# A change to a kernel

A Trainium2 kernel in raw Bass. Each change is traced through the code before it is run; then its result is given, and at the end why.

## The inputs

From the reference program:

~~~python
D_MODEL = 1024
BATCH = 1
SEQ = 512
DEPTH = 1
CHUNK = 64
Q_BLOCK = 128
DSA_WIDTH = D_MODEL // 2
DSA_HEAD_DIM = 64
DSA_HEADS = DSA_WIDTH // DSA_HEAD_DIM
IDX_HEADS = 8
IDX_DIM = 64
TOPK_MAX = 256
HG_WIDTH = D_MODEL - DSA_WIDTH
HG_DK = 128
HG_HEADS = HG_WIDTH // HG_DK
HG_DV = HG_WIDTH // HG_HEADS
D_FF = ((8 * D_MODEL // 3 + 255) // 256) * 256
ALPHA = (2.0 * DEPTH) ** 0.25
BETA = (8.0 * DEPTH) ** -0.25
LN_EPS = 1e-5
RMS_EPS = 1e-6
SPLIT_SIZES = (DSA_WIDTH, DSA_WIDTH, DSA_WIDTH, IDX_HEADS * IDX_DIM, IDX_DIM, IDX_HEADS,
               HG_HEADS * HG_DK, HG_HEADS * HG_DK, HG_WIDTH, HG_WIDTH)
D_PROJ = sum(SPLIT_SIZES)
kernel_name = "hybrid_dsa_hgrn2_deepnorm_block"
_drawn_inputs = setup_inputs
def setup_inputs(seed: int = 0) -> dict:
    key = jax.random.key(seed)
    keys = jax.random.split(key, 16)
    f32 = jnp.float32
    x = jax.random.normal(keys[0], (BATCH, SEQ, D_MODEL), f32)
    col_scale = []
    for j, s in enumerate(SPLIT_SIZES):
        col_scale.append(jnp.full((s,), BETA if j in (2, 8) else 1.0, f32))
    col_scale = jnp.concatenate(col_scale)
    w_in = jax.random.normal(keys[1], (DEPTH, D_MODEL, D_PROJ), f32) * (D_MODEL ** -0.5) * col_scale
    w_out = jax.random.normal(keys[2], (DEPTH, D_MODEL, D_MODEL), f32) * (D_MODEL ** -0.5) * BETA
    hg_lb_logits = 0.1 * jax.random.normal(keys[3], (DEPTH + 1, HG_HEADS * HG_DK), f32)
    hg_norm_g = 1.0 + 0.02 * jax.random.normal(keys[4], (DEPTH, HG_WIDTH), f32)
    ln1_g = 1.0 + 0.02 * jax.random.normal(keys[5], (DEPTH, D_MODEL), f32)
    ln1_b = 0.02 * jax.random.normal(keys[6], (DEPTH, D_MODEL), f32)
    w_gate = jax.random.normal(keys[7], (DEPTH, D_MODEL, D_FF), f32) * (D_MODEL ** -0.5) * BETA
    w_up = jax.random.normal(keys[8], (DEPTH, D_MODEL, D_FF), f32) * (D_MODEL ** -0.5) * BETA
    w_down = jax.random.normal(keys[9], (DEPTH, D_FF, D_MODEL), f32) * (D_FF ** -0.5) * BETA
    ln2_g = 1.0 + 0.02 * jax.random.normal(keys[10], (DEPTH, D_MODEL), f32)
    ln2_b = 0.02 * jax.random.normal(keys[11], (DEPTH, D_MODEL), f32)
    return {"x": x, "w_in": w_in, "w_out": w_out, "hg_lb_logits": hg_lb_logits,
            "hg_norm_g": hg_norm_g, "ln1_g": ln1_g, "ln1_b": ln1_b, "w_gate": w_gate,
            "w_up": w_up, "w_down": w_down, "ln2_g": ln2_g, "ln2_b": ln2_b}
def setup_inputs(seed=0):
    import zlib
    import numpy as np
    out = dict(_drawn_inputs(seed))
    spreads = {}
    factors = {'hg_lb_logits': 3.249,
     'hg_norm_g': 8.0,
     'ln1_g': 2.694,
     'ln1_b': 2.732,
     'ln2_g': 2.921,
     'ln2_b': 2.83}
    for name, (base, spread) in spreads.items():
        noise = np.random.default_rng([zlib.crc32(name.encode()), seed]).standard_normal(out[name].shape)
        drawn = base * np.exp(spread * noise) if base else spread * noise
        out[name] = __import__('jax').numpy.asarray(drawn.astype(out[name].dtype))
    for name, factor in factors.items():
        out[name] = (out[name] * factor).astype(out[name].dtype)
    return out
~~~

## The kernel

This version passes the check below. Parts that the changes do not touch are left out, as marked.

~~~python
from contextlib import ExitStack
import concourse.bass as bass
from concourse import mybir
F32 = mybir.dt.float32
F32R = mybir.dt.float32r
I32 = mybir.dt.int32
ALU = mybir.AluOpType
ACT = mybir.ActivationFunctionType
P = 128
SEQ, D = 512, 1024
TILES = SEQ // P
KT = D // P
HEADS, DH = 8, 64
TOPK = 128
HG = 4
CH = 64
NCH = SEQ // CH
FF = 2816
FT = FF // P
ALPHA = 2.0 ** 0.25
LN_EPS, RMS_EPS = 1e-5, 1e-6
IDX_SCALE = (64 ** -0.5) * (8 ** -0.5)
NEG = -3.0e38
TAKEN = -3.4e38
FAR = -1.0e30
LEVELS = [32, 16, 8, 4, 2, 1]
IN_SLABS = [("iq", 1536, 256), ("iq", 1792, 256), ("ik", 2048, 72),
# ... lines 28 to 31 left out
N_IN = len(IN_SLABS)
OUT_SLABS = [(4, 0), (0, 0), (4, 1), (0, 1)]
W0 = N_IN
G0 = W0 + len(OUT_SLABS)
NPAIR = FT // 2
D0 = G0 + 2 * NPAIR
DOWN_ROWS = [(half, f) for half in range(2) for f in range(FT)]
NDOWN = len(DOWN_ROWS) // 4
UNITS = [(n, u, kind) for n, (kind, _, w) in enumerate(IN_SLABS) for u in range(2 if w == 256 else 1)]
NU = len(UNITS)
FIRST = {kind: min(j for j, v in enumerate(UNITS) if v[2] == kind) for _, _, kind in UNITS}
INDEX_AT = FIRST["hf"] + 1
TURN_TILES = (3, 2, 1)
SELECT_STEPS = [(r, op, i) for r in range(TOPK // 8) for op in ("max", "take") for i in TURN_TILES]
SELECT_A_UNIT = 4
DIAG_AT = 14
LEVEL_AT = [15 + 2 * l for l in range(len(LEVELS))]
KD_AT = 29
U_AT = [31, 32]
STEPS = HEADS * TILES
NPROB = 5
def build(nc, x, w_in, w_out, hg_lb_logits, hg_norm_g, ln1_g, ln1_b, w_gate, w_up, w_down,
          ln2_g, ln2_b, out):
    x_d = x.rearrange("a (i p) d -> p (a i) d", p=P)
    out_d = out.rearrange("a (i p) d -> p (a i) d", p=P)
    win_d = w_in.rearrange("a (k p) n -> p (a k) n", p=P)
    wout_d = w_out.rearrange("a (k p) n -> p (a k) n", p=P)
    gate_d = w_gate.rearrange("a (k p) n -> p (a k) n", p=P)
    up_d = w_up.rearrange("a (k p) n -> p (a k) n", p=P)
    down_d = w_down.rearrange("a (f p) n -> p (a f) n", p=P)
    with ExitStack() as ctx:
        def sem(name):
            return ctx.enter_context(nc.semaphore(name))
        top = [16512]
        def at(name, shape, dt, offset):
            return nc.alloc_sbuf_tensor_at(name, shape, dt, offset=offset)
        def keep(name, shape, dt=F32):
            size = 4
            for s in shape[1:]:
                size *= s
            t = at(name, shape, dt, top[0])
            top[0] += (size + 31) // 32 * 32
            assert top[0] <= 229344, (name, top[0])
            return t
        ctx.enter_context(nc.sbuf_tensor("arena", [P, 52000], F32))
        ident = keep("ident", [P, P])
        mean_w = keep("mean_w", [P, P])
# ... lines 79 to 93 left out
        rinv = keep("rinv", [P, STEPS])
# ... lines 95 to 100 left out
        eps_rms = keep("eps_rms", [P, 1])
# ... lines 102 to 106 left out
        zone = top[0]
# ... lines 108 to 111 left out
        GT = keep("GT", [P, HG, SEQ])
        kkT = keep("kkT", [P, HG, SEQ])
        hgT = keep("hgT", [P, HG, SEQ])
        AT = keep("AT", [P, HG * TILES, P])
        kdN = keep("kdN", [P, HG * TILES, P])
        sq = keep("sq", [P, HG, SEQ])
        qT = keep("qT", [P, 4, SEQ])
        kT = keep("kT", [P, 4, SEQ])
# ... lines 120 to 124 left out
        probs = keep("probs", [P, NPROB, SEQ])
        o = zone + 16384
        iqT = at("iqT", [P, 4, SEQ], F32, o)
        ikT = at("ikT", [P, SEQ], F32, o + 8192)
        rel = at("rel", [P, 2, SEQ], F32, o + 10240)
        iwT = at("iwT", [P, SEQ], F32, o + 14336)
        state = at("state", [P, HG, NCH - 1, P], F32, o)
        probsT = at("probsT", [P, 2, TILES, SEQ], F32, zone + 32768)
        oT = at("oT", [P, HG, SEQ], F32, zone + 65536)
        vtmp = at("vtmp", [P, 2, SEQ], F32, zone + 73728)
        x_in = at("x_in", [P, TILES, D], F32, zone + 81920)
        x1 = at("x1", [P, TILES, D], F32, zone)
        g1 = at("g1", [P, D], F32, o)
        b1 = at("b1", [P, D], F32, o + 4096)
        g2 = at("g2", [P, D], F32, o + 8192)
# ... lines 140 to 148 left out
        ps = ctx.enter_context(nc.psum_tensor("ps", [P, 8, 512], F32))
# ... lines 150 to 156 left out
        unit_done, unit_out = sem("unit_done"), sem("unit_out")
        vturn, vturn_out = sem("vturn"), sem("vturn_out")
        iw_turned, iw_ready = sem("iw_turned"), sem("iw_ready")
        idx_done, rel_done, acc_done = sem("idx_done"), sem("rel_done"), sem("acc_done")
        topk_step, mask_ready = sem("topk_step"), sem("mask_ready")
        qk_done, biased, masked = sem("qk_done"), sem("biased"), sem("masked")
        exp_done, rinv_done, normed = sem("exp_done"), sem("rinv_done"), sem("normed")
        pT_done, pT_out = sem("pT_done"), sem("pT_out")
        pv_done, a_hi_done, a_lo_done = sem("pv_done"), sem("a_hi_done"), sem("a_lo_done")
        lb_step, lb_exp = sem("lb_step"), sem("lb_exp")
        f_done, kk_done, ln_done, G_done = sem("f_done"), sem("kk_done"), sem("ln_done"), sem("G_done")
        hg_scaled = sem("hg_scaled")
        A_clear, A_step = sem("A_clear"), sem("A_step")
# ... lines 170 to 175 left out
        o_ps, o_out, sq_done, ms_ps, rms_ln, rms_done = (
            sem(s) for s in ("o_ps", "o_out", "sq_done", "ms_ps", "rms_ln", "rms_done"))
# ... lines 178 to 188 left out
        def size_of(n):
            return KT * IN_SLABS[n][2] if n < N_IN else 2048
        def wait_used(eng, n):
            if n < N_IN:
                eng.wait_ge(unit_done, sum(1 for m, _, _ in UNITS if m <= n))
            elif n < G0 - 1:
                eng.wait_ge(out_used, n - W0 + 1)
            elif n < G0:
                eng.wait_ge(mix_done, TILES)
            elif n < D0:
                eng.wait_ge(ff_ps, 2 * (n - G0) + 2)
            else:
                eng.wait_ge(down_used, n - D0 + 1)
        def sc(i):
            return score[:, SC0[i]:SC0[i] + P * (i + 1)]
        def runs(q):
            half, f = DOWN_ROWS[4 * q]
            a = min(4, FT - f)
            return [((0, a), (f, f + a))] + ([((a, 4), (0, 4 - a))] if a < 4 else [])
        @block.sync
        def _(sp):
            def load(n, parts):
                if n >= 2:
                    sp.wait_ge(lo_done, n - 1)
                for dst, src in parts:
                    sp.dma_start(dst, src).then_inc(raw_loaded[n % 2], 16)
            def load_in(n):
                _, c, w = IN_SLABS[n]
                load(n, [(raw[:, n % 2, 0:KT * w].rearrange("p (k n) -> p k n", k=KT), win_d[:, :, c:c + w])])
            def load_out(q):
                k0, half = OUT_SLABS[q]
                load(W0 + q, [(raw[:, (W0 + q) % 2, :].rearrange("p (k n) -> p k n", k=4),
                               wout_d[:, k0:k0 + 4, half * 512:half * 512 + 512])])
# ... lines 222 to 226 left out
            load_out(1)
            sp.wait_ge(o_ps, HG)
            for i in range(TILES):
                sp.dma_start(x1[:, i, :], x_d[:, i, :]).then_inc(x1_loaded[i], 16)
# ... lines 231 to 252 left out
        def _(pe):
            mm, turn = nc.tensor.matmul, nc.tensor.transpose
            def three(o, a_hi, a_lo, b_hi, b_lo, first, end):
                mm(o, a_hi, b_hi, start=first, stop=False)
                mm(o, a_hi, b_lo, start=False, stop=False)
                return mm(o, a_lo, b_hi, start=False, stop=end)
# ... lines 259 to 269 left out
            def product(o, slab, u, m, w, end_sem, wait_x=None):
                for kt in range(KT):
                    if wait_x is not None:
                        pe.wait_ge(wait_x, kt + 1)
                    c = kt * w + u * P
                    last = three(o, w_hi[:, slab, c:c + m], w_lo[:, slab, c:c + m], xT_hi[:, kt, :], xT_lo[:, kt, :],
                                 kt == 0, kt == KT - 1)
                last.then_inc(end_sem, 1)
            def unit(j):
                n, u, kind = UNITS[j]
                w = IN_SLABS[n][2]
                m = min(w, P)
                if u == 0:
                    pe.wait_ge(lo_done, n + 1)
                if j >= 2:
                    pe.wait_ge(unit_out, j - 1)
                product(ps[0:m, j % 2, :], n % 2, u, m, w, unit_done, xT_lo_done if j == 0 else None)
            def turn_v(t):
                pe.wait_ge(unit_out, (FIRST["hi"] + t if t < 4 else FIRST["dv"] + t - 4) + 1)
                if t >= 2:
                    pe.wait_ge(vturn_out, t - 1)
                for i in range(TILES):
                    last = turn(ps[:, 4 + t % 2, i * P:(i + 1) * P], vtmp[:, t % 2, i * P:(i + 1) * P], ident[:])
                last.then_inc(vturn, 1)
            def index():
                pe.wait_ge(unit_out, FIRST["ik"] + 1)
                for i in range(TILES):
                    last = turn(ps[:, 4, i * 8:i * 8 + 8], iwT[0:8, i * P:(i + 1) * P], ident[0:8, 0:8])
                last.then_inc(iw_turned, 1)
                for j in range(HEADS * len(TURN_TILES)):
                    h, i = j // 3, TURN_TILES[j % 3]
                    a = 64 * (h % 2)
                    if j >= 2:
                        pe.wait_ge(rel_done, j - 1)
                    mm(ps[:, 2 + j % 2, 0:P * (i + 1)], iqT[a:a + 64, h // 2, i * P:(i + 1) * P],
                       ikT[a:a + 64, 0:P * (i + 1)], start=True, stop=True).then_inc(idx_done, 1)
            def pair(t, p):
                return t[:, p // 4, (p % 4) * P:(p % 4 + 1) * P]
            def diagonal():
                pe.wait_ge(unit_out, FIRST["hq"] + HG)
                pe.wait_ge(kk_done, HG)
                pe.wait_ge(rel_done, HEADS * len(TURN_TILES))
                for p in range(HG * TILES):
                    bank = (6, 7, 2, 3)[p // 4]
                    last = mm(ps[:, bank, (p % 4) * P:(p % 4 + 1) * P], pair(kkT, p), pair(hqT, p),
                              start=(p % 4 == 0), stop=(p % 4 == 3), skip_group_check=True)
                    if p % 4 == 3:
                        last.then_inc(diag_ps, 1)
            def level(l):
                m = LEVELS[l]
                pe.wait_ge(lev_mul, 2 * (l + 1))
                pe.wait_ge(A_step, 4 + 2 * l)
                for p in range(HG * TILES):
                    X = pair(E1 if l % 2 else E0, p)
                    second = X.rearrange("p (b t) -> p b t", t=2 * m)[:, :, m:2 * m]
                    o = ps[:, 2 + p // 8, (p % 8) * CH:(p % 8 + 1) * CH].rearrange("p (b t) -> p b t", t=m)
                    last = mm(o, X, second, start=(p % 8 == 0), stop=(p % 8 == 7), skip_group_check=True)
                    if p % 8 == 7:
                        last.then_inc(lev_ps, 1)
            def turn_kd():
                pe.wait_ge(kd_mul, 1)
                pe.wait_ge(A_step, 4 + 2 * len(LEVELS))
                for p in range(HG * TILES):
                    bank = (6, 7, 2, 3)[p // 4]
                    last = turn(ps[:, bank, (p % 4) * P:(p % 4 + 1) * P], pair(kkT, p), ident[:])
                    if p % 4 == 3:
                        last.then_inc(kd_ps, 1)
            def chunk_sums(h0):
                pe.wait_ge(kd_out, HG)
                if h0:
                    pe.wait_ge(state_step, 2 * (NCH - 1))
                pe.wait_ge(vturn_out, HG)
                for h in (h0, h0 + 1):
                    for c in range(NCH - 1):
                        b, f = CH * (c % 2), (c // 2) * P
                        last = mm(ps[:, (2, 6)[h % 2] + c % 2, f:f + P], kdN[b:b + CH, 4 * h + c // 2, :],
                                  hvN[b:b + CH, c // 2, h * P:(h + 1) * P], start=(c < 2), stop=(c >= NCH - 3),
                                  skip_group_check=True)
                last.then_inc(U_ps, 1)
            def outputs():
                pe.wait_ge(qg_mul, 1)
                pe.wait_ge(vturn_out, 2 * HG)
                pe.wait_ge(state_step, 4 * (NCH - 1))
                for h in range(HG):
                    bank = 4 + h
                    for p in range(TILES):
                        mm(ps[:, bank, p * P:(p + 1) * P], hvN[:, p, h * P:(h + 1) * P], AT[:, 4 * h + p, :],
                           start=(p == 0), stop=False, skip_group_check=True)
                    for c in range(1, NCH):
                        last = mm(ps[:, bank, c * CH:(c + 1) * CH], state[:, h, c - 1, :], hqT[:, h, c * CH:(c + 1) * CH],
                                  start=False, stop=(c == NCH - 1), skip_group_check=True)
                    last.then_inc(o_ps, 1)
            for j in range(NU):
                unit(j)
# ... lines 364 to 371 left out
                if j in LEVEL_AT:
                    level(LEVEL_AT.index(j))
                if j == KD_AT:
                    turn_kd()
                if j in U_AT:
                    chunk_sums(2 * U_AT.index(j))
            turn_v(2 * HG - 1)
            outputs()
            pe.wait_ge(unit_out, NU)
            for h in range(HG):
                pe.wait_ge(sq_done, h + 1)
                mm(ps[:, h, :], mean_w[:], sq[:, h, :], start=True, stop=True).then_inc(ms_ps, 1)
            def qk(a):
                h, i = a // 4, a % 4
                b = 64 * (h % 2)
                if a == 0:
                    pe.wait_ge(sq_done, HG)
                    pe.wait_ge(o_out, HG)
                if a >= 2:
                    pe.wait_ge(biased, a - 1)
                mm(ps[:, 4 + a % 2, 0:P * (i + 1)], qT[b:b + 64, h // 2, i * P:(i + 1) * P],
                   kT[b:b + 64, h // 2, 0:P * (i + 1)], start=True, stop=True).then_inc(qk_done, 1)
            def turn_p(a):
                i = a % 4
                pe.wait_ge(normed, a + 1)
                if a >= 2:
                    pe.wait_ge(pT_out, a - 1)
                for j in range(i + 1):
                    last = turn(ps[:, 6 + a % 2, j * P:(j + 1) * P], probs[:, a % NPROB, j * P:(j + 1) * P], ident[:])
                last.then_inc(pT_done, 1)
            def pv(h):
                pe.wait_ge(pT_out, 4 * h + 4)
                g, b = h // 2, 64 * (h % 2)
                if h == 0:
                    pe.wait_ge(rms_ln, HG)
                if h >= 4:
                    pe.wait_ge(a_lo_done, g - 1)
                for j in range(TILES):
                    last = mm(ps[b:b + 64, 2 + g % 2, j * P:SEQ], vN[:, j, h * DH:(h + 1) * DH],
                              probsT[:, h % 2, j, j * P:SEQ], start=(j == 0), stop=(j == TILES - 1))
                last.then_inc(pv_done, 1)
            for s in range(STEPS + 7):
                if s < STEPS:
                    qk(s)
                if 0 <= s - 3 < STEPS:
                    turn_p(s - 3)
                if s - 8 >= 0 and (s - 8) % 4 == 0 and (s - 8) // 4 < HEADS - 1:
                    pv((s - 8) // 4)
            def mix(q):
                n = W0 + q
                k0, half = OUT_SLABS[q]
                pe.wait_ge(lo_done, n + 1)
                order = [(kk, i) for kk in range(4) for i in range(TILES)]
                if q == 3:
                    order = [(kk, i) for i in range(TILES) for kk in range(4)]
                for kk, i in order:
                    c, r = slice(i * P, (i + 1) * P), slice(kk * 512, (kk + 1) * 512)
                    last = three(ps[:, (4 if half == 0 else 0) + i, :], xT_hi[:, k0 + kk, c], xT_lo[:, k0 + kk, c],
                                 w_hi[:, n % 2, r], w_lo[:, n % 2, r], k0 == 4 and kk == 0, k0 == 0 and kk == 3)
                    if q == 1 and kk == 3 and i < TILES - 1 or q == 3 and kk == 3:
                        last.then_inc(mix_half if q == 1 else mix_done, 1)
                if q < 3:
                    last.then_inc(out_used, 1)
            pe.wait_ge(pT_out, STEPS)
            pe.wait_ge(r_lo, HG)
            mix(0)
            pv(HEADS - 1)
            pe.wait_ge(a_lo_done, 4)
            for q in (1, 2, 3):
                mix(q)
            for i in range(TILES):
                pe.wait_ge(ln_norm, i + 1)
                for kt in range(4):
                    last = turn(ps[:, 4 + kt, i * P:(i + 1) * P], x1n[:, i, kt * P:(kt + 1) * P], ident[:])
# ... lines 446 to 482 left out
        def _(act):
            def cp(o, i, scale=1.0):
                return nc.scalar.activation(o, i, ACT.Copy, scale=scale)
            arrived = [0, 0]
            def split_hi(n):
                arrived[n % 2] += 32 if (n >= D0 and DOWN_ROWS[4 * (n - D0)][1] + 4 > FT) else 16
                act.wait_ge(raw_loaded[n % 2], arrived[n % 2])
                if n >= 2:
                    wait_used(act, n - 2)
                size = size_of(n)
                cp(w_hi[:, n % 2, 0:size], raw[:, n % 2, 0:size]).then_inc(hi_done, 1)
            act.dma_start(small[0:8, :], hg_lb_logits.rearrange("l (h k) -> (l h) k", k=P)).then_inc(small_loaded, 16)
            act.dma_start(small[8:12, :], hg_norm_g.rearrange("a (h v) -> (a h) v", v=P)).then_inc(small_loaded, 16)
# ... lines 496 to 499 left out
            for kt in range(KT):
                act.wait_ge(xT_ps, kt + 1)
                cp(xT_hi[:, kt, :], ps[:, 4 + kt % 4, :]).then_inc(xT_hi_done, 1)
                if kt == 3:
                    split_hi(0)
            split_hi(1)
            def out_of(j):
# ... lines 507 to 525 left out
                elif kind == "hg":
                    nc.scalar.activation(hgT[:, g, :], src, ACT.Silu).then_inc(unit_out, 1)
                elif kind == "dk":
                    cp(kT[:, g, :], src).then_inc(unit_out, 1)
                else:
                    cp(qT[:, g, :], src, DH ** -0.5).then_inc(unit_out, 1)
            def turned_v(t):
                act.wait_ge(vturn, t + 1)
                dst, g = (hvN, t) if t < HG else (vN, t - HG)
                cp(dst[:, :, g * P:(g + 1) * P], ps[:, 4 + t % 2, :].rearrange("p (i f) -> p i f", i=TILES)
                   ).then_inc(vturn_out, 1)
            def relus():
                act.wait_ge(iw_turned, 1)
                cp(iw_n[:].rearrange("p i h -> p (i h)"), ps[:, 4, 0:32], IDX_SCALE).then_inc(iw_ready, 1)
                for j in range(HEADS * len(TURN_TILES)):
                    i = TURN_TILES[j % 3]
                    act.wait_ge(idx_done, j + 1)
                    if j >= 2:
                        act.wait_ge(acc_done, j - 1)
                    nc.scalar.activation(rel[:, j % 2, 0:P * (i + 1)], ps[:, 2 + j % 2, 0:P * (i + 1)],
                                         ACT.Relu).then_inc(rel_done, 1)
            def level_exp(l):
                e = E1 if l % 2 else E0
                act.wait_ge(lev_sub, 2 * (l + 1))
                nc.scalar.activation(e[:], e[:], ACT.Exp).then_inc(lev_exp, 1)
            def late_exps(part):
                if part == 0:
                    nc.scalar.activation(chunk_decay[:], GT[:].rearrange("p h (c t) -> p h c t", t=CH)[:, :, :, CH - 1],
                                         ACT.Exp).then_inc(cd_exp, 1)
                    act.wait_ge(kd_sub, 1)
                    nc.scalar.activation(E0[:], E0[:], ACT.Exp).then_inc(kd_exp, 1)
                else:
                    act.wait_ge(lev_ps, 2 * len(LEVELS))
                    nc.scalar.activation(E1[:], GT[:], ACT.Exp).then_inc(qg_exp, 1)
            def kd_turned():
                for h in range(HG):
                    act.wait_ge(kd_ps, h + 1)
                    cp(kdN[:, 4 * h:4 * h + 4, :], ps[:, (6, 7, 2, 3)[h], :].rearrange("p (a k) -> p a k", k=P)
                       ).then_inc(kd_out, 1)
            for j in range(NU):
# ... lines 566 to 573 left out
                if j == FIRST["hq"]:
                    for g in range(HG):
                        act.wait_ge(kk_done, g + 1)
                        nc.scalar.activation(GT[:, g, :], GT[:, g, :], ACT.Ln).then_inc(ln_done, 1)
                if j == INDEX_AT:
                    relus()
# ... lines 580 to 587 left out
            turned_v(2 * HG - 1)
            for h in range(HG):
                act.wait_ge(o_ps, h + 1)
                if h == 0:
                    act.wait_ge(vturn_out, 2 * HG)
                nc.scalar.activation(sq[:, h, :], ps[:, 4 + h, :], ACT.Square).then_inc(sq_done, 1)
                cp(oT[:, h, :], ps[:, 4 + h, :]).then_inc(o_out, 1)
            for h in range(HG):
                act.wait_ge(ms_ps, h + 1)
                nc.scalar.activation(sq[:, h, :], ps[:, h, :], ACT.Ln, bias=eps_rms[:, 0:1]).then_inc(rms_ln, 1)
                act.wait_ge(rms_ln, h + 1)
                nc.scalar.activation(sq[:, h, :], sq[:, h, :], ACT.Exp, scale=-0.5).then_inc(rms_done, 1)
            def exps(a):
                i = a % 4
                pr = probs[:, a % NPROB, 0:P * (i + 1)]
                act.wait_ge(masked, a + 1)
                nc.scalar.activation(pr, pr, ACT.Exp, bias=nmax[:, a:a + 1], scale=-1.0,
                                     accum_out=rsum[:, a:a + 1]).then_inc(exp_done, 1)
            def turned_p(a):
                h, i = a // 4, a % 4
                act.wait_ge(pT_done, a + 1)
                if a == 0:
                    act.wait_ge(qg_exp, 1)
                if h >= 2 and i == 0:
                    act.wait_ge(pv_done, h - 1)
                cp(probsT[:, h % 2, 0:i + 1, i * P:(i + 1) * P],
                   ps[:, 6 + a % 2, 0:P * (i + 1)].rearrange("p (j q) -> p j q", q=P)).then_inc(pT_out, 1)
            def a_high(g):
                act.wait_ge(pv_done, 2 * g + 2)
                cp(xT_hi[:, g, :], ps[:, 2 + g % 2, :]).then_inc(a_hi_done, 1)
            def r_high(h):
                act.wait_ge(r_b, h + 1)
                cp(xT_hi[:, 4 + h, :], hgT[:, h, :]).then_inc(r_hi, 1)
            for s in range(STEPS + 4):
                if s < STEPS:
                    exps(s)
                if s >= 4:
                    turned_p(s - 4)
                if s in (8, 9, 10, 11):
                    r_high(s - 8)
                if s - 16 in (0, 8, 16):
                    a_high((s - 16) // 8)
            a_high(3)
            split_hi(W0 + 2)
            split_hi(W0 + 3)
            split_hi(G0)
            def root(s, i):
                k = s * TILES + i
                act.wait_ge(ln_step, 2 * k + 2)
                nc.scalar.activation(spread[:, k:k + 1], moments[:, k, 1:2], ACT.Ln, bias=eps_ln[:, 0:1]).then_inc(ln_log, 1)
                act.wait_ge(ln_log, k + 1)
                nc.scalar.activation(spread[:, k:k + 1], spread[:, k:k + 1], ACT.Exp, scale=-0.5).then_inc(ln_inv, 1)
            def normalise(s, i):
                k = s * TILES + i
                act.wait_ge(ln_shift, k + 1)
                dst = x1n if s == 0 else x1
                nc.scalar.activation(dst[:, i, :], x1[:, i, :], ACT.Identity, scale=spread[:, k:k + 1],
                                     bias=shift[:, k:k + 1]).then_inc(ln_norm, 1)
            for i in range(TILES):
                root(0, i)
                normalise(0, i)
            split_hi(G0 + 1)
            for kt in range(KT):
# ... lines 651 to 653 left out
                nc.scalar.activation(x1T_v[:, kt % 2, :], ps[:, 4 + kt if kt < 4 else kt - 4, :], ACT.Identity,
                                     scale=g1_t[:, kt:kt + 1], bias=b1_t[:, kt:kt + 1]).then_inc(x1T_v_done, 1)
            def hidden_hi(q):
                if q >= 2:
                    wait_used(act, D0 + q - 2)
                for c, f in runs(q):
                    last = cp(h_hi[:, q % 2, c[0]:c[1], :], hT[:, f[0]:f[1], :])
                last.then_inc(hs_hi, 1)
# ... lines 662 to 680 left out
        def _(dve):
            V = nc.vector
            def split_lo(n):
                dve.wait_ge(hi_done, n + 1)
                size = size_of(n)
                V.tensor_tensor(w_lo[:, n % 2, 0:size], raw[:, n % 2, 0:size], w_hi[:, n % 2, 0:size].bitcast(F32),
                                ALU.subtract).then_inc(lo_done, 1)
# ... lines 688 to 695 left out
            dve.wait_ge(lb_exp, 1)
            V.tensor_tensor(lb_m[:], lb_e[:, 0, :], lb_e[:, 1, :], ALU.add).then_inc(lb_step, 1)
            dve.wait_ge(lb_step, 3)
            V.reciprocal(lb_m[:], lb_m[:]).then_inc(lb_step, 1)
# ... lines 700 to 730 left out
            def select_keys(count):
                for k in range(selected[0], min(selected[0] + count, len(SELECT_STEPS))):
                    _, op, i = SELECT_STEPS[k]
                    if k >= 3:
                        dve.wait_ge(topk_step, k - 2)
                    if op == "max":
                        V.max(out=top8[:, i, :], in_=sc(i)).then_inc(topk_step, 1)
                    else:
                        V.match_replace(out=sc(i), in_to_replace=top8[:, i, :], in_values=sc(i),
                                        imm_value=TAKEN).then_inc(topk_step, 1)
                selected[0] += count
            def cumulate():
                for g in range(HG):
                    dve.wait_ge(ln_done, g + 1)
                    V.tensor_tensor_scan(out=GT[:, g, :], data0=keep_state[:], data1=GT[:, g, :], initial=0.0,
                                         op0=ALU.mult, op1=ALU.add).then_inc(G_done, 1)
            def keep_diagonal():
                dve.wait_ge(A_clear, 1)
                for h in range(HG):
                    dve.wait_ge(diag_ps, h + 1)
                    V.copy_predicated(out=AT[:, 4 * h:4 * h + 4, :],
                                      mask=ident[:].bitcast(I32).unsqueeze(1).broadcast_to([P, 4, P]),
                                      data=ps[:, (6, 7, 2, 3)[h], :].rearrange("p (a t) -> p a t", t=P)).then_inc(A_step, 1)
            def keep_level(l):
                m = LEVELS[l]
                for b in range(2):
                    dve.wait_ge(lev_ps, 2 * l + b + 1)
                    dve.wait_ge(A_step, 4 if l == 0 else 3 + 2 * l + b)
                    dst = AT[:, 8 * b:8 * b + 8, :].rearrange("p a (b t) -> p a b t", t=2 * m)[:, :, :, m:2 * m]
                    msk = level_mask[:, l, :].rearrange("p (b t) -> p b t", t=m).unsqueeze(1).broadcast_to([P, 8, CH // m, m])
                    src = ps[:, 2 + b, :].rearrange("p (a b t) -> p a b t", a=8, t=m)
                    V.copy_predicated(out=dst, mask=msk, data=src).then_inc(A_step, 1)
            def states(h0):
# ... lines 764 to 768 left out
                for c in range(NCH - 1):
                    for h in (h0, h0 + 1):
                        U = ps[:, (2, 6)[h % 2] + c % 2, (c // 2) * P:(c // 2 + 1) * P]
# ... lines 772 to 800 left out
            for i in TURN_TILES:
                V.tensor_scalar(mask[:, M0[i]:M0[i] + P * (i + 1)], sc(i), TAKEN, FAR, ALU.not_equal,
                                ALU.mult).then_inc(mask_ready, 1)
            dve.wait_ge(mask_ready, 5)
            def bias(a):
                h, i = a // 4, a % 4
                n = P * (i + 1)
                pr = probs[:, a % NPROB, 0:n]
                dve.wait_ge(qk_done, a + 1)
                if a >= NPROB:
                    dve.wait_ge(pT_done, a - NPROB + 1)
                V.scalar_tensor_tensor(out=pr, in0=dist[:, 384 - P * i:384 - P * i + n], scalar=-(2.0 ** -(h + 1)),
                                       in1=ps[:, 4 + a % 2, 0:n], op0=ALU.mult, op1=ALU.add).then_inc(biased, 1)
                dve.wait_ge(biased, a + 1)
                V.tensor_tensor_reduce(out=pr, in0=pr, in1=mask[:, M0[i]:M0[i] + n], scale=-1.0, scalar=3.0e38,
                                       op0=ALU.add, op1=ALU.min, accum_out=nmax[:, a:a + 1]).then_inc(masked, 1)
            def inverse(a):
                dve.wait_ge(exp_done, a + 1)
                V.reciprocal(rinv[:, a:a + 1], rsum[:, a:a + 1]).then_inc(rinv_done, 1)
            def a_low(g):
                dve.wait_ge(a_hi_done, g + 1)
                V.tensor_tensor(xT_lo[:, g, :], ps[:, 2 + g % 2, :], xT_hi[:, g, :].bitcast(F32),
                                ALU.subtract).then_inc(a_lo_done, 1)
            def r_low(h):
                dve.wait_ge(r_hi, h + 1)
                V.tensor_tensor(xT_lo[:, 4 + h, :], hgT[:, h, :], xT_hi[:, 4 + h, :].bitcast(F32),
                                ALU.subtract).then_inc(r_lo, 1)
            def gate_r(h):
                dve.wait_ge(rms_done, h + 1)
                dve.wait_ge(o_out, h + 1)
                V.tensor_tensor(oT[:, h, :], oT[:, h, :], sq[:, h, :], ALU.mult).then_inc(r_a, 1)
                dve.wait_ge(r_a, h + 1)
                dve.wait_ge(hg_scaled, h + 1)
                V.tensor_tensor(hgT[:, h, :], oT[:, h, :], hgT[:, h, :], ALU.mult).then_inc(r_b, 1)
            for s in range(STEPS + 2):
                if s < STEPS:
                    bias(s)
                if s >= 2:
                    inverse(s - 2)
                if s in (4, 5, 6, 7):
                    gate_r(s - 4)
                if s in (10, 11, 12, 13):
                    r_low(s - 10)
                if s - 18 in (0, 8):
                    a_low((s - 18) // 8)
            a_low(2)
            a_low(3)
            split_lo(W0 + 2)
            split_lo(W0 + 3)
            def residual(s, i, half):
                c = slice(half * 512, half * 512 + 512)
                bank = ((4, 0) if s == 0 else (0, 4))[half] + i
                count = (2 * s + half) * TILES + i
                V.scalar_tensor_tensor(out=x1[:, i, c], in0=x1[:, i, c], scalar=ALPHA, in1=ps[:, bank, :],
                                       op0=ALU.mult, op1=ALU.add).then_inc(res_done, 1)
                dve.wait_ge(res_done, count + 1)
                return V.bn_stats(out=stats[:, s * TILES + i, half, :], in_=x1[:, i, c])
            def aggregate(s, i):
                k = s * TILES + i
                dve.wait_ge(ln_step, 2 * k + 1)
                V.bn_aggr(out=moments[:, k, :], in_=stats[:, k, :, :]).then_inc(ln_step, 1)
            def shift_of(s, i):
                k = s * TILES + i
                dve.wait_ge(ln_inv, k + 1)
                V.scalar_tensor_tensor(out=shift[:, k:k + 1], in0=moments[:, k, 0:1], scalar=-1.0,
                                       in1=spread[:, k:k + 1], op0=ALU.mult, op1=ALU.mult).then_inc(ln_shift, 1)
            for i in range(TILES):
                if i < TILES - 1:
# ... lines 869 to 888 left out
            def hidden_lo(q):
                dve.wait_ge(hs_hi, q + 1)
                for c, f in runs(q):
                    last = V.tensor_tensor(h_lo[:, q % 2, c[0]:c[1], :], hT[:, f[0]:f[1], :],
                                           h_hi[:, q % 2, c[0]:c[1], :].bitcast(F32), ALU.subtract)
                last.then_inc(hs_lo, 1)
            for j in range(NPAIR):
# ... lines 896 to 901 left out
                for u in range(2):
                    dve.wait_ge(ff_ps, 4 * j + 3 + u)
                    dve.wait_ge(silu_done, 2 * j + u + 1)
                    V.tensor_tensor(hT[:, 2 * j + u, :], ps[:, (0 if j % 2 else 4) + 2 + u, :], silu_g[:, j % 2, u, :],
                                    ALU.mult).then_inc(h_done, 1)
                split_lo(G0 + 2 * j + 3)
            for q in range(2, NDOWN):
# ... lines 909 to 915 left out
            def scale_g(i):
                dve.wait_ge(ln_norm, TILES + i + 1)
                V.tensor_tensor(x1[:, i, :], x1[:, i, :], g2[:], ALU.mult).then_inc(ln_g, 1)
# ... lines 919 to 930 left out
        def _(pool):
            g = nc.gpsimd
            n = [0]
            def then(ins):
                n[0] += 1
                ins.then_inc(const_step, 1)
                pool.wait_ge(const_step, n[0])
# ... lines 938 to 959 left out
            g.memset(AT[:], 0.0).then_inc(A_clear, 1)
            pool.wait_ge(lb_step, 6)
            for h in range(HG):
                pool.wait_ge(unit_out, FIRST["hf"] + h + 1)
                g.tensor_scalar(GT[:, h, :], kkT[:, h, :], one_lb[:, h:h + 1], lb[:, h:h + 1], ALU.mult,
                                ALU.add).then_inc(f_done, 1)
                pool.wait_ge(f_done, h + 1)
                g.tensor_scalar(kkT[:, h, :], GT[:, h, :], -1.0, 1.0, ALU.mult, ALU.add).then_inc(kk_done, 1)
            def halves(t, m):
                v = t[:].rearrange("p h (b t) -> p (h b) t", t=2 * m)
                return v[:, :, 0:m], v[:, :, m:2 * m]
            def sub(l):
                m = LEVELS[l]
                if l >= 2:
                    pool.wait_ge(lev_ps, 2 * (l - 1))
                G1, G2 = halves(GT, m)
                e1, e2 = halves(E1 if l % 2 else E0, m)
                ref = G1[:, :, m - 1:m].broadcast_to([P, HG * SEQ // (2 * m), m])
                g.tensor_tensor(e1, ref, G1, ALU.subtract).then_inc(lev_sub, 1)
                g.tensor_tensor(e2, G2, ref, ALU.subtract).then_inc(lev_sub, 1)
            def mul(l):
                m = LEVELS[l]
                pool.wait_ge(lev_exp, l + 1)
                e1, e2 = halves(E1 if l % 2 else E0, m)
                k1, _ = halves(kkT, m)
                _, q2 = halves(hqT, m)
                g.tensor_tensor(e1, e1, k1, ALU.mult).then_inc(lev_mul, 1)
                g.tensor_tensor(e2, e2, q2, ALU.mult).then_inc(lev_mul, 1)
            pool.wait_ge(G_done, HG)
            pool.wait_ge(acc_done, 24)
            sub(0)
            sub(1)
            pool.wait_ge(unit_out, FIRST["hq"] + HG)
            for l in range(len(LEVELS)):
                mul(l)
                if l == 3:
                    pool.wait_ge(small_out, 1)
                    for h in range(HG):
                        pool.wait_ge(unit_out, FIRST["hg"] + h + 1)
                        g.tensor_scalar(hgT[:, h, :], hgT[:, h, :], norm_g[:, h:h + 1], None, ALU.mult
                                        ).then_inc(hg_scaled, 1)
                if l + 2 < len(LEVELS):
                    sub(l + 2)
            pool.wait_ge(lev_ps, 2 * (len(LEVELS) - 1))
            Gc = GT[:].rearrange("p h (c t) -> p (h c) t", t=CH)
            g.tensor_tensor(E0[:].rearrange("p h (c t) -> p (h c) t", t=CH),
                            Gc[:, :, CH - 1:CH].broadcast_to([P, HG * NCH, CH]), Gc, ALU.subtract).then_inc(kd_sub, 1)
            pool.wait_ge(kd_exp, 1)
            pool.wait_ge(diag_ps, HG)
            g.tensor_tensor(kkT[:], E0[:], kkT[:], ALU.mult).then_inc(kd_mul, 1)
            pool.wait_ge(qg_exp, 1)
            g.tensor_tensor(hqT[:], E1[:], hqT[:], ALU.mult).then_inc(qg_mul, 1)
            for a in range(STEPS):
                pr = probs[:, a % NPROB, 0:P * (a % 4 + 1)]
                pool.wait_ge(rinv_done, a + 1)
                g.tensor_scalar(pr, pr, rinv[:, a:a + 1], None, ALU.mult).then_inc(normed, 1)
            pool.wait_ge(par_loaded, 64)
            for i in range(TILES):
                pool.wait_ge(ln_norm, i + 1)
                g.tensor_tensor(x1[:, i, :], x1n[:, i, :], g1[:], ALU.mult).then_inc(x1_g, 1)
                pool.wait_ge(x1_g, i + 1)
                g.tensor_tensor(x1[:, i, :], x1[:, i, :], b1[:], ALU.add).then_inc(ln_b, 1)
            for i in range(TILES):
                pool.wait_ge(ln_g, i + 1)
                g.tensor_tensor(x1[:, i, :], x1[:, i, :], b2[:], ALU.add).then_inc(ln_b, 1)
_INS = ["x", "w_in", "w_out", "hg_lb_logits", "hg_norm_g", "ln1_g", "ln1_b", "w_gate", "w_up", "w_down",
        "ln2_g", "ln2_b"]
def kernel(**inputs):
# ... lines 1028 to 1032 left out
    for name in _INS:
        a = np.ascontiguousarray(inputs[name])
        arrays[f"in_{name}"] = a
        args.append(nc.dram_tensor(f"in_{name}", a.shape, mybir.dt.from_np(a.dtype), kind="ExternalInput").ap())
    args.append(nc.dram_tensor("out_y", (1, SEQ, D), F32, kind="ExternalOutput").ap())
# ... lines 1038 to 1040 left out
~~~

## The check

Each version is built for the chip and then run in the instruction-level simulator with its race detector on. The run must end, and the outputs must be finite and agree with the reference within bounds. A version can fail by a data race, a semaphore race, a deadlock, NaN or inf, wrong values, a read of memory that it has not written, or a refusal by the build. The simulator fills memory that was never written with NaN and refuses most reads of bytes that still belong to an earlier tile. The race detector takes semaphore waits and drains, with what follows from them, as order. Queue order serves between TensorE's matmuls and transposes, except in the row-tile case below; on another engine it does not order a compute instruction's write after an earlier compute instruction's read, whatever the distance. It also counts as data races, when nothing orders them, two engines on one PSUM bank and 32-partition quadrant, reads included; two matmuls from different row tiles of one tiling mode into one bank and quadrant; and two Pool instructions in which different Q7 cores both read or both write the same 16 partitions, the cores being counted from each operand's start partition. A wait on an engine's compute instruction covers its earlier compute instructions. Most reads of SBUF or PSUM bytes last written under another tensor's name are refused, padding included.

## Change 1, to the kernel above

~~~diff
--- before.py
+++ after.py
@@ -49,7 +49,9 @@
 KD_AT = 29
 U_AT = [31, 32]
 STEPS = HEADS * TILES
+LAG = 4
 NPROB = 5
+QK_BANKS = (0, 1, 4, 5)
 def build(nc, x, w_in, w_out, hg_lb_logits, hg_norm_g, ln1_g, ln1_b, w_gate, w_up, w_down,
           ln2_g, ln2_b, out):
     x_d = x.rearrange("a (i p) d -> p (a i) d", p=P)
@@ -130,6 +132,7 @@
         iwT = at("iwT", [P, SEQ], F32, o + 14336)
         state = at("state", [P, HG, NCH - 1, P], F32, o)
         probsT = at("probsT", [P, 2, TILES, SEQ], F32, zone + 32768)
+        diag_inv = at("diag_inv", [P, 4, P], F32, zone + 57344)
         oT = at("oT", [P, HG, SEQ], F32, zone + 65536)
         vtmp = at("vtmp", [P, 2, SEQ], F32, zone + 73728)
         x_in = at("x_in", [P, TILES, D], F32, zone + 81920)
@@ -160,7 +163,7 @@
         idx_done, rel_done, acc_done = sem("idx_done"), sem("rel_done"), sem("acc_done")
         topk_step, mask_ready = sem("topk_step"), sem("mask_ready")
         qk_done, biased, masked = sem("qk_done"), sem("biased"), sem("masked")
-        exp_done, rinv_done, normed = sem("exp_done"), sem("rinv_done"), sem("normed")
+        exp_done, rinv_done, diag_ready = sem("exp_done"), sem("rinv_done"), sem("diag_ready")
         pT_done, pT_out = sem("pT_done"), sem("pT_out")
         pv_done, a_hi_done, a_lo_done = sem("pv_done"), sem("a_hi_done"), sem("a_lo_done")
         lb_step, lb_exp = sem("lb_step"), sem("lb_exp")
@@ -375,53 +378,59 @@
                     turn_kd()
                 if j in U_AT:
                     chunk_sums(2 * U_AT.index(j))
-            turn_v(2 * HG - 1)
-            outputs()
-            pe.wait_ge(unit_out, NU)
-            for h in range(HG):
-                pe.wait_ge(sq_done, h + 1)
-                mm(ps[:, h, :], mean_w[:], sq[:, h, :], start=True, stop=True).then_inc(ms_ps, 1)
             def qk(a):
                 h, i = a // 4, a % 4
                 b = 64 * (h % 2)
                 if a == 0:
+                    pe.wait_ge(unit_out, NU)
+                if a == 2:
+                    pe.wait_ge(rms_ln, HG)
+                if a >= 4:
+                    pe.wait_ge(biased, a - 3)
+                mm(ps[:, QK_BANKS[a % 4], 0:P * (i + 1)], qT[b:b + 64, h // 2, i * P:(i + 1) * P],
+                   kT[b:b + 64, h // 2, 0:P * (i + 1)], start=True, stop=True).then_inc(qk_done, 1)
+            def turn_p(a):
+                i = a % 4
+                pe.wait_ge(diag_ready, a + 1)
+                if a == 0:
                     pe.wait_ge(sq_done, HG)
                     pe.wait_ge(o_out, HG)
                 if a >= 2:
-                    pe.wait_ge(biased, a - 1)
-                mm(ps[:, 4 + a % 2, 0:P * (i + 1)], qT[b:b + 64, h // 2, i * P:(i + 1) * P],
-                   kT[b:b + 64, h // 2, 0:P * (i + 1)], start=True, stop=True).then_inc(qk_done, 1)
-            def turn_p(a):
-                i = a % 4
-                pe.wait_ge(normed, a + 1)
-                if a >= 2:
                     pe.wait_ge(pT_out, a - 1)
                 for j in range(i + 1):
-                    last = turn(ps[:, 6 + a % 2, j * P:(j + 1) * P], probs[:, a % NPROB, j * P:(j + 1) * P], ident[:])
+                    last = mm(ps[:, 6 + a % 2, j * P:(j + 1) * P], probs[:, a % NPROB, j * P:(j + 1) * P],
+                              diag_inv[:, a % 4, :], start=(j == 0), stop=(j == i), skip_group_check=True)
                 last.then_inc(pT_done, 1)
             def pv(h):
                 pe.wait_ge(pT_out, 4 * h + 4)
                 g, b = h // 2, 64 * (h % 2)
-                if h == 0:
-                    pe.wait_ge(rms_ln, HG)
                 if h >= 4:
                     pe.wait_ge(a_lo_done, g - 1)
                 for j in range(TILES):
                     last = mm(ps[b:b + 64, 2 + g % 2, j * P:SEQ], vN[:, j, h * DH:(h + 1) * DH],
                               probsT[:, h % 2, j, j * P:SEQ], start=(j == 0), stop=(j == TILES - 1))
                 last.then_inc(pv_done, 1)
-            for s in range(STEPS + 7):
+            turn_v(2 * HG - 1)
+            qk(0)
+            qk(1)
+            outputs()
+            for h in range(HG):
+                pe.wait_ge(sq_done, h + 1)
+                if h >= 2:
+                    pe.wait_ge(o_out, h - 1)
+                mm(ps[:, 2 + h, :], mean_w[:], sq[:, h, :], start=True, stop=True).then_inc(ms_ps, 1)
+            for s in range(2, STEPS + LAG):
                 if s < STEPS:
                     qk(s)
-                if 0 <= s - 3 < STEPS:
-                    turn_p(s - 3)
-                if s - 8 >= 0 and (s - 8) % 4 == 0 and (s - 8) // 4 < HEADS - 1:
-                    pv((s - 8) // 4)
-            def mix(q):
+                if s >= LAG:
+                    turn_p(s - LAG)
+                if s >= LAG + 4 and (s - LAG) % 4 == 0 and (s - LAG) // 4 <= HEADS - 1:
+                    pv((s - LAG) // 4 - 1)
+            def mix(q, rows=range(4)):
                 n = W0 + q
                 k0, half = OUT_SLABS[q]
                 pe.wait_ge(lo_done, n + 1)
-                order = [(kk, i) for kk in range(4) for i in range(TILES)]
+                order = [(kk, i) for kk in rows for i in range(TILES)]
                 if q == 3:
                     order = [(kk, i) for i in range(TILES) for kk in range(4)]
                 for kk, i in order:
@@ -430,12 +439,13 @@
                                  w_hi[:, n % 2, r], w_lo[:, n % 2, r], k0 == 4 and kk == 0, k0 == 0 and kk == 3)
                     if q == 1 and kk == 3 and i < TILES - 1 or q == 3 and kk == 3:
                         last.then_inc(mix_half if q == 1 else mix_done, 1)
-                if q < 3:
+                if q < 3 and rows[-1] == 3:
                     last.then_inc(out_used, 1)
             pe.wait_ge(pT_out, STEPS)
             pe.wait_ge(r_lo, HG)
-            mix(0)
+            mix(0, range(2))
             pv(HEADS - 1)
+            mix(0, range(2, 4))
             pe.wait_ge(a_lo_done, 4)
             for q in (1, 2, 3):
                 mix(q)
@@ -591,10 +601,9 @@
                 if h == 0:
                     act.wait_ge(vturn_out, 2 * HG)
                 nc.scalar.activation(sq[:, h, :], ps[:, 4 + h, :], ACT.Square).then_inc(sq_done, 1)
-                cp(oT[:, h, :], ps[:, 4 + h, :]).then_inc(o_out, 1)
             for h in range(HG):
                 act.wait_ge(ms_ps, h + 1)
-                nc.scalar.activation(sq[:, h, :], ps[:, h, :], ACT.Ln, bias=eps_rms[:, 0:1]).then_inc(rms_ln, 1)
+                nc.scalar.activation(sq[:, h, :], ps[:, 2 + h, :], ACT.Ln, bias=eps_rms[:, 0:1]).then_inc(rms_ln, 1)
                 act.wait_ge(rms_ln, h + 1)
                 nc.scalar.activation(sq[:, h, :], sq[:, h, :], ACT.Exp, scale=-0.5).then_inc(rms_done, 1)
             def exps(a):
@@ -618,15 +627,15 @@
             def r_high(h):
                 act.wait_ge(r_b, h + 1)
                 cp(xT_hi[:, 4 + h, :], hgT[:, h, :]).then_inc(r_hi, 1)
-            for s in range(STEPS + 4):
+            for s in range(STEPS + LAG):
                 if s < STEPS:
                     exps(s)
-                if s >= 4:
-                    turned_p(s - 4)
-                if s in (8, 9, 10, 11):
-                    r_high(s - 8)
-                if s - 16 in (0, 8, 16):
-                    a_high((s - 16) // 8)
+                if s >= LAG:
+                    turned_p(s - LAG)
+                if s in (9, 10, 11, 12):
+                    r_high(s - 9)
+                if s - LAG - 9 in (0, 8, 16):
+                    a_high((s - LAG - 9) // 8)
             a_high(3)
             split_hi(W0 + 2)
             split_hi(W0 + 3)
@@ -810,7 +819,7 @@
                 if a >= NPROB:
                     dve.wait_ge(pT_done, a - NPROB + 1)
                 V.scalar_tensor_tensor(out=pr, in0=dist[:, 384 - P * i:384 - P * i + n], scalar=-(2.0 ** -(h + 1)),
-                                       in1=ps[:, 4 + a % 2, 0:n], op0=ALU.mult, op1=ALU.add).then_inc(biased, 1)
+                                       in1=ps[:, QK_BANKS[a % 4], 0:n], op0=ALU.mult, op1=ALU.add).then_inc(biased, 1)
                 dve.wait_ge(biased, a + 1)
                 V.tensor_tensor_reduce(out=pr, in0=pr, in1=mask[:, M0[i]:M0[i] + n], scale=-1.0, scalar=3.0e38,
                                        op0=ALU.add, op1=ALU.min, accum_out=nmax[:, a:a + 1]).then_inc(masked, 1)
@@ -832,18 +841,21 @@
                 dve.wait_ge(r_a, h + 1)
                 dve.wait_ge(hg_scaled, h + 1)
                 V.tensor_tensor(hgT[:, h, :], oT[:, h, :], hgT[:, h, :], ALU.mult).then_inc(r_b, 1)
-            for s in range(STEPS + 2):
+            bias(0)
+            bias(1)
+            for h in range(HG):
+                dve.wait_ge(sq_done, h + 1)
+                V.tensor_copy(oT[:, h, :], ps[:, 4 + h, :]).then_inc(o_out, 1)
+            for s in range(2, STEPS + 2):
+                inverse(s - 2)
                 if s < STEPS:
                     bias(s)
-                if s >= 2:
-                    inverse(s - 2)
-                if s in (4, 5, 6, 7):
-                    gate_r(s - 4)
-                if s in (10, 11, 12, 13):
-                    r_low(s - 10)
-                if s - 18 in (0, 8):
-                    a_low((s - 18) // 8)
-            a_low(2)
+                if s in (5, 6, 7, 8):
+                    gate_r(s - 5)
+                if s in (11, 12, 13, 14):
+                    r_low(s - 11)
+                if s - LAG - 11 in (0, 8, 16):
+                    a_low((s - LAG - 11) // 8)
             a_low(3)
             split_lo(W0 + 2)
             split_lo(W0 + 3)
@@ -1010,9 +1022,12 @@
             pool.wait_ge(qg_exp, 1)
             g.tensor_tensor(hqT[:], E1[:], hqT[:], ALU.mult).then_inc(qg_mul, 1)
             for a in range(STEPS):
-                pr = probs[:, a % NPROB, 0:P * (a % 4 + 1)]
                 pool.wait_ge(rinv_done, a + 1)
-                g.tensor_scalar(pr, pr, rinv[:, a:a + 1], None, ALU.mult).then_inc(normed, 1)
+                if a == 0:
+                    pool.wait_ge(o_ps, HG)
+                if a >= 4:
+                    pool.wait_ge(pT_done, a - 3)
+                g.tensor_scalar(diag_inv[:, a % 4, :], ident[:], rinv[:, a:a + 1], None, ALU.mult).then_inc(diag_ready, 1)
             pool.wait_ge(par_loaded, 64)
             for i in range(TILES):
                 pool.wait_ge(ln_norm, i + 1)
~~~

### Trace

1. Diff in order.
 - Constants LAG=4 and QK_BANKS=(0,1,4,5).
 - `diag_inv`, at zone+57344, 4·128·4 = 2048 bytes.
 - Semaphore `normed` becomes `diag_ready`.
 - PE: `qk` gets four banks; qk(0), qk(1) go before `outputs()`; `turn_p` becomes a matmul by `diag_inv`; mean matmuls move to banks 2..5; `pv` timing changes; `mix(0)` is cut in two.
 - ACT: the oT copy is removed, Ln reads bank 2+h, and the schedule shifts.
 - DVE: takes the oT copies, with a new order of inverse, bias, gate, r_low, a_low.
 - Pool: writes `diag_inv` instead of scaling `probs`.

2. Which bytes does `diag_inv` cover? Lines 108-111 are left out. oT at +65536, vtmp at +73728, x_in at +81920 and 8192 bytes per keep fit GT at +32768, kkT +40960, hgT +49152, AT +57344, kdN +65536, sq +73728, qT +81920. `diag_inv` then ends at +59392, inside AT. probsT ends at +49152, so neither it nor hgT is touched. AT's last readers are the matmuls of `outputs()`; Pool does `if a == 0: pool.wait_ge(o_ps, HG)`. DVE's writes of AT precede its `state_step` increments, on which `outputs()` waits. Pool writes all 128 columns of a slot before `turn_p` reads them, so the bytes carry the new name. Ordered.

3. Slot reuse. Pool a=4 waits `pT_done` ≥ 1, the last matmul of turn_p(0), which read slot 0. a=17 waits 14, covering turn_p(13), slot 1. a=31 waits 28, covering turn_p(27), slot 3. All Pool operands start at partition 0, so each core keeps its own partitions. `ident` and `rinv` are SBUF operands and the output is SBUF, which is legal for Pool.

4. Is the matmul still a transpose? `mm(o, probs block, diag_inv)` gives out[key, q] = Σ probs[r, key]·diag[r, q] = probs[q, key]·rinv[q]. That is the old value, one nonzero term per element. Flags: `start=(j == 0)` clears the whole bank's bits over four quadrants; blocks j=1..3 write other columns without start, find clear bits and overwrite, as the Trainium skill's PSUM page states. For i=0, start and stop are both true. Both operands are F32 in SBUF, and N=128 fits.

5. Are the exps finished when `turn_p` reads? `diag_ready` a+1 follows `rinv_done` a+1, which follows `exp_done` a+1. Pool no longer writes probs. bias(5) overwrites slot 0 after `pT_done` ≥ 1; bias(31) overwrites slot 1 after `pT_done` ≥ 27, turn_p(26). Both readers are covered.

6. Banks 0 and 1. qk(0) waits `unit_out` NU, so every unit product has been evacuated. qk(4) waits biased ≥ 1; qk(31) waits 28, the reader of qk(27) in bank 5. qk(0) uses row tile 0 and qk(4) uses row tile 64 in the same bank: could these race? biased 1 follows qk_done 1, so a semaphore separates them, and the same holds at each reuse.

7. Mean matmuls. Banks 2 and 3 held chunk sums; `outputs()` waited on `state_step` 28, the total for both head pairs (the reads inside `states` are partly left out). Bank 4 (h=2): sq_done ≥ 3 covers the Square of bank 4 and o_out ≥ 1 the DVE copy of it. Bank 5 (h=3): o_out ≥ 2. Ln reads 2+h after ms_ps h+1. qk(2) into bank 4 waits rms_ln HG, which covers qk(3) in bank 5 and pv(0) in bank 2 too. The removed wait at pv(0) is thus replaced.

8. oT copies on DVE: `dve.wait_ge(sq_done, h + 1)` puts the copy of bank 4+h after ACT's Square of that bank, while ACT's next Square is in another bank. The destination lies over kdN, whose readers in `chunk_sums` precede o_ps. gate_r waits o_out h+1 before using oT. turn_p(0) in bank 6 waits sq_done HG and o_out HG, which covers banks 6 and 7.

9. Does the early qk block anything? Before outputs PE now waits `unit_out` NU. `outputs()` needs vturn_out 8, and turned_v(7) comes after ACT's whole unit loop, so the new wait demands nothing further. DVE's bias(0), bias(1) need qk_done 1 and 2, both before `outputs()`; only then does DVE wait sq_done. `states` precedes them in DVE's order as far as the printed lines show. No cycle here.

10. Steady loop, s=12. PE: qk(12) needs biased 9; turn_p(8) needs diag_ready 9 (inverse(8), DVE s=10) and pT_out 7 (ACT s=10); pv(1) needs pT_out 8 (ACT s=11). DVE: inverse(10) needs exps(10); bias(12) needs pT_done 8, turn_p(7) at PE s=11. ACT: turned_p(8) needs pT_done 9 and pv_done 1, from PE s=8. Every dependency points to an earlier point.

11. Rare calls. gate_r runs at DVE s=5..8, r_high at ACT s=9..12, r_low at DVE s=11..14. a_high(0) at ACT s=13 needs pv(1) from PE s=12; a_low(0) is at DVE s=15. pv(4) at PE s=24 needs a_lo_done 1; pv(6) at s=32 needs 2, from DVE s=23. a_high(2) at s=29 needs pv(5) from s=28, and a_low(2) is at s=31. PE's last trip is s=35 with turn_p(31); ACT's is s=35 with turned_p(31). pv(7) remains for the tail. turned_p(28) at ACT s=32 needs pv_done 6, from s=28.

12. Split mix. mix(0, range(2)) writes banks 4..7 after pT_out 32, which implies every bias and every turned block is read. pv(7) writes bank 3 after a_lo_done 2. mix(0, range(2,4)) continues with start false; `out_used` rises once, as rows[-1]==3 only there. a_high(3) precedes split_hi(W0+2) on ACT, so no cycle. mix(2) in banks 0..3 comes after a_lo_done 4, and banks 0,1 were last read by bias. xT_hi rows 0..3 are not read by mix(0), since k0=4.

13. Weighing. No fault was found. The riskiest new access is Pool's first write of `diag_inv` over AT, closed by `pool.wait_ge(o_ps, HG)`; next is mean matmul h=2 into bank 4, closed by the sq_done and o_out waits. Residual doubt lies in overlays and sync loads in left-out lines. The forecast is a pass.

Verdict before the run: it passes the check (chance of passing: 88 in 100).

### Result

The version passed the check.

## Why change 1 passed

A near version failed with a data race:

~~~text
PsumBankConflict: PSUM bank conflict (core 0): Activation READ(ps) and the earlier DVE READ(ps) both use PSUM bank 4, partitions 0-31, and nothing orders them: the earlier instruction is DVE instruction #219 and engine Activation is only synchronized with DVE instructions through #209.
Prior Instruction I-4790 : DVE TensorCopy wait:S[o_ps]>=1 out=[dt.float32@oT_100_set:[[2048, 128], [1, 512]]] in=[dt.float32@ps_set+2048:[[4096, 128], [1, 512]]]  update:S[o_out]++1
[cut]
~~~

From that version to this one:

~~~diff
--- before.py
+++ after.py
@@ -845,5 +845,5 @@
             bias(1)
             for h in range(HG):
-                dve.wait_ge(o_ps, h + 1)
+                dve.wait_ge(sq_done, h + 1)
                 V.tensor_copy(oT[:, h, :], ps[:, 4 + h, :]).then_inc(o_out, 1)
             for s in range(2, STEPS + 2):
~~~

The easiest place to break was the move of the `oT` copies from ACT to DVE. In the kernel before the change one engine did both reads of bank 4+h: the Square and then `cp(oT[:, h, :], ps[:, 4 + h, :])`, so they could not collide. After the change DVE reads the bank that ACT squares. `dve.wait_ge(sq_done, h + 1)` makes each copy start only after the Square of the same bank is complete. ACT's next Square is in another bank.

The near version waited on `o_ps` instead. That orders the copy after PE's outputs and says nothing about ACT. Its message names DVE TensorCopy I-4790, with `S[o_ps]>=1` and source `ps_set+2048`, which is bank 4, so h = 0. It sets that against an Activation read of `ps`, likely the Square of h = 0. Activation was synchronized with DVE only through #209, and the copy is #219.

The rule is in the check's text and on the Trainium skill's PSUM page: two engines on one bank and quadrant collide, reads included. The page measured wrong data and status 1004 for such reads. This kernel on a chip is not run.

Bank 4's next writer, the mean matmul for h = 2, waits `sq_done` 3 and `o_out` 1, so both readers have finished.

The trace in hindsight. The forecast was right. Step 8 decided it: it quotes the `sq_done` wait and places the copy after ACT's Square. Step 7 closes the next writers of banks 4 and 5. 

Step 13 ranked the `diag_inv` write first and did not list DVE's `sq_done` wait; the near run shows that replacing that wait alone is enough to fail.

Steps 2, 7 and 9 leaned on left-out code: the layout, and the reads and order inside `states`. For AT a printed line also closes it: `turn_kd` waits `A_step` 16 on PE before `outputs()`. The pass settles, for the simulator, the doubt about overlays and sync loads.

To carry over. When a read of a PSUM bank moves to another engine, check that it is ordered against the reads left on the old engine, since a wait on the producer alone does not keep two readers of one bank and quadrant apart.
